# A change to a kernel

A Trainium2 kernel in raw Bass. Each change is traced through the code before it is run; then its result is given, and at the end why.

## The inputs

From the reference program:

~~~python
D_MODEL = 1024
BATCH = 1
SEQ = 512
DEPTH = 1
HEAD_DIM = 64
GROUP_WIDTH = D_MODEL // 4
MIX_WIDTH = 4 * GROUP_WIDTH
N_GROUP_HEADS = GROUP_WIDTH // HEAD_DIM
SHORT_CONV_K = 3
DSWA_CONFIGS = ((128, 1), (512, 4), (2048, 16))
POOL_WINDOWS = (2, 4, 8, 16)
POOL_GROUP = GROUP_WIDTH // len(POOL_WINDOWS)
ROPE_THETA = 500000.0
ROPE_DIM = HEAD_DIM // 4
Q_BLOCK = 128
MEM_LEN = 256
XA_HEADS = 4
XA_HEAD_DIM = D_MODEL // XA_HEADS
D_FF = ((8 * D_MODEL // 3 + 127) // 128) * 128
FFN_CONV_K = 3
RMS_EPS = 1e-6
NEG_INF = -1e30
FORGET_BIAS_INIT = 3.0
N_IN = 3 * GROUP_WIDTH + 3 * GROUP_WIDTH + 3 * GROUP_WIDTH + N_GROUP_HEADS + GROUP_WIDTH
N_MIXERS = 2
N_HYENA_LAYERS = (DEPTH + N_MIXERS - 1) // N_MIXERS
N_NA_LAYERS = DEPTH // N_MIXERS
GRID_W = 64
HY_SHORT_CONV = 3
HY_EMB_DIM = 33
HY_N_BANDS = (HY_EMB_DIM - 1) // 2
HY_FILTER_WIDTH = 64
HY_FAST_DECAY_PCT = 0.3
HY_SLOW_DECAY_PCT = 1.5
HY_DECAY_TARGET = 1e-2
NA_HEADS = 16
NA_KH = 8
NA_KW = 16
def setup_inputs(seed=0):
    out = dict(first_inputs(seed))
    for name, value in second_inputs(seed + 1).items():
        if name != "x":
            out[name + "_2"] = value
    return out
def setup_inputs(seed=0):
    import zlib
    import numpy as np
    out = dict(_drawn_inputs(seed))
    spreads = {}
    factors = {'b_forget': 64.0,
     'pool_scale': 5.553,
     'g_xa': 8.0,
     'g_mem': 8.0,
     'g_ffn': 3.406,
     'norm_mix_2': 3.19,
     'norm_ffn_2': 13.656,
     'norm_final_2': 23.158,
     'hy_b_in_2': 3.112,
     'hy_conv_b_2': 3.36,
     'hy_f_b1_2': 8.0,
     'hy_f_b2_2': 8.0,
     'hy_f_b3_2': 8.0,
     'hy_f_freq_2': 8.0,
     'hy_b_out_2': 27.577}
    for name, (base, spread) in spreads.items():
        noise = np.random.default_rng([zlib.crc32(name.encode()), seed]).standard_normal(out[name].shape)
        drawn = base * np.exp(spread * noise) if base else spread * noise
        out[name] = __import__('jax').numpy.asarray(drawn.astype(out[name].dtype))
    for name, factor in factors.items():
        out[name] = (out[name] * factor).astype(out[name].dtype)
    return out
~~~

## The kernel

This version passes the check below. Parts that the changes do not touch are left out, as marked.

~~~python
from contextlib import ExitStack
import concourse.bass as bass
import numpy as np
from concourse import mybir
F32 = mybir.dt.float32
F32R = mybir.dt.float32r
I32 = mybir.dt.int32
ACT = mybir.ActivationFunctionType
ALU = mybir.AluOpType
AX = mybir.AxisListType
P = 128
D = 1024
T = 512
M = 256
KT = D // P
NT = T // P
# ... lines 17 to 60 left out
VEC = {}
# ... lines 62 to 69 left out
JOBS = ["norm", "gates", "mlp0", "norm_mem", "rot0", "rot1", "mlp1", "rot2", "rot3", "mlp2", "vt0", "vt1", "c_tok", "c_row",
        "vt2", "vt3", "pool0", "pool1"]
JOB = {name: j for j, name in enumerate(JOBS)}
# ... lines 73 to 78 left out
def program(nc, a):
    with ExitStack() as ctx:
        base = 16512
        def at(name, shape, dt, offset):
            return nc.alloc_sbuf_tensor_at(name, shape, dt, offset=base + offset)
        def sem(name):
            return ctx.enter_context(nc.semaphore(name))
        KB = 1024
        h = at("h", [P, KT, T], F32, 0)
        op_hi = [at("opA_hi", [P, KT, T], F32R, 16 * KB), at("opB_hi", [P, KT, T], F32R, 48 * KB)]
# ... lines 89 to 95 left out
        vecs = at("vecs", [P, VECS], F32, o); o += 4 * ((VECS + 7) // 8 * 8)
        ident = at("ident", [P, P], F32, o); o += 512
# ... lines 98 to 103 stand in the diff
        sq = at("sq", [P, 2, T], F32, o)
        scores = at("scores", [P, 3 * T], F32, o); o += 4096
        mean_at = o
        mean = at("mean", [P, T], F32, o)
# ... lines 108 to 116 left out
        c_neg = at("c_neg", [P, 4, 4], F32, o); o += 64
# ... lines 118 to 121 left out
        c1 = (o + 127) // 128 * 128
        qk = at("qk", [P, 8, T], F32, c1)
        v_mem = at("v_mem", [P, 2, D], F32, c1)
        v_tok = at("v_tok", [P, NT, T], F32, c1 + 16 * KB)
        mg_hi = at("mg_hi", [P, KT, M], F32R, c1 + 24 * KB)
        mg_lo = at("mg_lo", [P, KT, M], F32R, c1 + 32 * KB)
        xq = at("xq", [P, KT, T], F32, c1 + 24 * KB)
# ... lines 129 to 135 stand in the diff
        mlp_x = at("mlp_x", [P, M], F32, c1 + 28 * KB)
        mlp_k = at("mlp_k", [P, M], F32, c1 + 29 * KB)
        mlp_h = [at("mlp_h0", [P, M], F32, c1 + 30 * KB), at("mlp_h1", [P, M], F32, c1 + 31 * KB),
                 at("mlp_h2", [P, M], F32, 0)]
        mlp_w = at("mlp_w", [P, 3, 64], F32, c1 + 32 * KB)
        mlp_b = at("mlp_b", [P, 4], F32, c1 + 32 * KB + 768)
# ... lines 142 to 162 left out
        sc_y = at("sc_y", [P, 2, T], F32, 64 * KB)
        tri = at("tri", [P, T], F32, 12 * KB)
# ... lines 165 to 175 stand in the diff
        mid_row_g = at("mid_row_g", [1, 4, P], F32, rstd_at)
        f_out = at("f_out", [P, 2, T], F32, 4 * KB)
# ... lines 178 to 184 stand in the diff
        x0_feat = at("x0_feat", [P, KT, T], F32, c1 + 34 * KB)
        g_spec = [scores[:, 0:2 * T].rearrange("p (a t) -> p a t", a=2), at("g_spec1", [P, 2, T], F32, c1 + 9 * KB)[:],
                  at("g_spec2", [P, 2, T], F32, c1 + 13 * KB)[:]]
        spec = at("spec", [P, 2, 4, T], F32, c1 + 50 * KB)
        eo_feat = at("eo_feat", [P, KT, T], F32, c1 + 50 * KB)
        nyq = at("nyq", [P, 2, P], F32R, c1 + 17 * KB)
        ones_r = at("ones_r", [P, P], F32R, c1 + 8320)
        mid_row = at("mid_row", [1, 4, P], F32, c1 + 42 * KB)
        hy_val_feat = at("hy_val_feat", [P, 4, T], F32, c1)
        sq_next = at("sq_next", [P, 2, T], F32, c1 + 44 * KB)
        acc_next = at("acc_next", [P, T], F32, c1 + 48 * KB)
        ps = ctx.enter_context(nc.psum_tensor("ps", [P, 8, T], F32))
        g_dram = nc.dram_tensor("g_dram", [2, 4, P, 2 * T], F32, kind="Internal").ap()
        c_dram = nc.dram_tensor("c_dram", [4, T], F32, kind="Internal").ap()
# ... lines 199 to 201 left out
        tri_in, pool_in, mask_in, diag_in, x_again = (sem(n) for n in (
            "tri_in", "pool_in", "mask_in", "diag_in", "x_again"))
# ... lines 204 to 206 left out
        g_fwd_in, g_mid_in, g_patched = sem("g_fwd_in"), sem("g_mid_in"), sem("g_patched")
# ... lines 208 to 211 left out
        norm_sum, norm_mean, norm_root, norm_rstd = sem("norm_sum"), sem("norm_mean"), sem("norm_root"), sem("norm_rstd")
        misc_done, late_read = sem("misc_done"), sem("late_read")
        misc_read = [sem("misc_read6"), sem("misc_read7")]
        raw_copied, v_copied, q_read, p_read, sc_copied, s_read, m_read = (sem(n) for n in (
# ... lines 216 to 219 left out
        rope_arg, rope_sin, rope_mul, roped, patched = (sem(n) for n in ("rope_arg", "rope_sin", "rope_mul", "roped", "patched"))
        gate_z, gate_exp, gate_log, gate_ready = (sem(n) for n in ("gate_z", "gate_exp", "gate_log", "gate_ready"))
        sc_mul, sc_tap, sc_out, pooled, squared_rstd = (sem(n) for n in ("sc_mul", "sc_tap", "sc_out", "pooled", "squared_rstd"))
        mix_hi, mix_lo = sem("mix_hi"), sem("mix_lo")
        mem_hi, mem_lo, mem_sq, mem_sum = sem("mem_hi"), sem("mem_lo"), sem("mem_sq"), sem("mem_sum")
        qk_done, masked, exped, probs_ready, transposed, pt_ready, pv_done, pv_hi, pv_lo = (sem(n) for n in (
            "qk_done", "masked", "exped", "probs_ready", "transposed", "pt_ready", "pv_done", "pv_hi", "pv_lo"))
        c_stored, c_keys_in, biased = sem("c_stored"), [sem("c_keys_in0"), sem("c_keys_in1")], sem("biased")
# ... lines 228 to 230 left out
        token0_done, token0_kept, token0_size = (sem(n) for n in ("token0_done", "token0_kept", "token0_size"))
        decay_abs, fnorm_done, fnorm_read, g_done, g_re, g_im = (sem(n) for n in (
            "decay_abs", "fnorm_done", "fnorm_read", "g_done", "g_re", "g_im"))
# ... lines 234 to 247 left out
            "fs_done", "fs_read", "inv_done", "inv_read", "pn_done", "skipped"))
        block = ctx.enter_context(nc.Block())
# ... lines 250 to 264 stand in the diff
                self.eng, self.counter, self.n, self.origin = eng, counter, 0, None
            def link(self, ins):
# ... lines 267 to 274 left out
        def load_filter(queue, half):
            cols = slice(half * T, (half + 1) * T)
            for rows in (slice(0, 64), slice(64, P)):
                queue.dma_start(f_out[rows], a["f_out"][:, :, cols]).then_inc(late_in[half], 16)
            queue.dma_start(decay[:], a["decay"][:, :, cols]).then_inc(late_in[half], 16)
        @block.sync
        def _(sp):
# ... lines 282 to 297 left out
            sp.wait_ge(s_read, 4)
# ... lines 299 to 338 left out
        def _(pool):
# ... lines 340 to 349 left out
            pool.wait_ge(misc_done, JOB["gates"] + 1)
# ... lines 351 to 353 left out
            pool.dma_start(pool_w[:], a["pool_w"]).then_inc(pool_in, 16)
            pool.dma_start(diag[:], a["masks"][1, :, T - P:T]).then_inc(diag_in, 16)
# ... lines 356 to 379 stand in the diff
                for kind in kinds:
                    one, other, op = ((e0, e1, ALU.add), (o0, o1, ALU.subtract), (e0, e1, ALU.subtract), (o0, o1, ALU.add))[kind]
                    nc.gpsimd.tensor_tensor(eo_gen[half][:, 2 * kind + n, :], one, other, op).then_inc(gen_fold, 1)
            for t in range(8):
                half, n, d = t // 4, t // 2 % 2, t % 2
# ... lines 385 to 393 stand in the diff
                pool.wait_ge(gen_taps, 2 * t + 2)
# ... lines 395 to 397 left out
                if d:
# ... lines 399 to 406 stand in the diff
            pool.wait_ge(token0_done, 2)
            pool.wait_ge(masked, 32)
            pool.wait_ge(biased, 16)
            pool.wait_ge(token0_size, 2)
            pool.dma_start(h[:], a["x_t"]).then_inc(x_again, 16)
            for t in range(8):
                pool.wait_ge(g_re, t + 1 + t // 4 + 1)
                pool.wait_ge(g_im, t + 1)
                pool.dma_start(g_dram[t // 4, t % 4], g_stage[t % 2].rearrange("p a t -> p (a t)")).then_inc(g_out[t % 2], 16)
            pool.wait_ge(pv_done, 48)
# ... lines 417 to 428 left out
            pool.wait_ge(norm_rstd, 5)
# ... lines 430 to 443 left out
        def _(act):
            A = nc.scalar
            def split_hi(m, p, first=False, past_fold=False, used=None):
# ... lines 447 to 451 left out
                A.copy(w_hi[:, p, :], raw[:, p, :]).then_inc(hi_ready, 1)
# ... lines 453 to 456 left out
            def root(i, width=T):
                act.wait_ge(norm_mean, i + 1 - (i > 5))
                A.activation(mean[:, 0:width], mean[:, 0:width], ACT.Sqrt).then_inc(norm_root, 1)
# ... lines 460 to 463 left out
            A.copy(w_hi[:, 0, 0:CHUNK], raw[:, 0, 0:CHUNK]).then_inc(hi_first, 1)
            act.wait_ge(vecs_in, 16)
            for k in range(KT):
                act.wait_ge(x_in[k // 2], 16)
                A.activation(op_hi[0][:, k, :], h[:, k, :], ACT.Copy, scale=vec("g_mix", k)).then_inc(next_hi, 1)
            act.wait_ge(raw_in[0], 16)
            A.copy(w_hi[:, 0, CHUNK:], raw[:, 0, CHUNK:]).then_inc(hi_ready, 1)
# ... lines 471 to 477 left out
            def raw_copy(c):
                n = ROPE_CHUNKS.index(c)
                act.wait_ge(chunk_done, c + 1)
                if n >= 2:
                    act.wait_ge(misc_done, JOB[f"rot{n - 2}"] + 1)
                A.copy(rope_raw[:, n % 2, :], ps[:, IN_BANK[c], :]).then_inc(raw_copied, 1)
            def v_copy(c):
                n = V_CHUNKS.index(c)
                act.wait_ge(chunk_done, c + 1)
                if n >= 2:
                    act.wait_ge(misc_done, JOB["vt1"] + 1)
                A.copy(v_raw[:, n % 2, :], ps[:, IN_BANK[c], :]).then_inc(v_copied, 1)
            def job_bank(name):
                j = JOB[name]
                act.wait_ge(misc_done, j + 1)
# ... lines 493 to 506 left out
            A.copy(gate_part[:], ps[:, 5, :]).then_inc(gate_copied, 1)
# ... lines 508 to 527 left out
            A.activation(gate_tmp[:, 2, :], gate_tmp[:, 1, :], ACT.Ln, bias=1.0).then_inc(gate_log, 1)
# ... lines 529 to 541 left out
            act.wait_ge(misc_done, JOB["mlp2"] + 1)
# ... lines 543 to 546 left out
            act.wait_ge(norm_rstd, 1)
            act.wait_ge(misc_done, JOB["gates"] + 1)
            A.activation(rstd2[:], rstd[:], ACT.Square).then_inc(squared_rstd, 1)
            def exp_unit(u):
                act.wait_ge(masked, u + 1)
                A.activation(unit_scores(u), unit_scores(u), ACT.Exp, scale=-1.0,
# ... lines 553 to 575 stand in the diff
                    act.wait_ge(late_in[half], 48)
                    A.activation(decay[:], decay[:], ACT.Abs).then_inc(decay_abs, 1)
# ... lines 578 to 580 left out
                for w in range(2):
                    A.activation(eo_gen[half][:, 4 * w + 2 * d + n, :], decay[:, d, :], ACT.Exp, scale=vec("neg_t", 4 * w + n)
                                 ).then_inc(gen_exp, 1)
# ... lines 584 to 596 stand in the diff
                    act.wait_ge(gen_taps, 2 * t + w + 1)
                    A.activation(ps[:, 2 + w, :], eo_gen[half][:, 4 * w + 2 * d + n, :], ACT.Abs).then_inc(tap_size, 1)
            exp_unit(0)
            for u in range(32):
                i = u - 16
                if u in SPLITS:
# ... lines 603 to 614 stand in the diff
                    t = u // 8
                    act.wait_ge(chunk_done, 15 + 2 * t)
                    if t:
                        act.wait_ge(sc_mul, t)
                    A.copy(sc_c[:], ps[:, IN_BANK[14 + 2 * t], :]).then_inc(sc_copied, 1)
                if u in (8, 9):
                    out, _ = job_bank(f"pool{u - 8}")
                    A.activation(op_hi[1][:, u - 2, :], out, ACT.Copy, scale=vec("pool_scale", u - 8)).then_inc(mix_hi, 1)
                if u in (8, 12):
                    t = u // 12
                    act.wait_ge(sc_mul, t + 1)
                    if t == 0:
# ... lines 627 to 633 stand in the diff
                        A.copy(op_hi[1][:, t, :], sc_y[:, t, :]).then_inc(mix_hi, 1)
                if i >= 0 and i % 2 == 0:
# ... lines 636 to 638 left out
                if i == 7:
                    act.wait_ge(gen_done, 8)
                    act.wait_ge(gen_exp, 8)
                    load_filter(act, 1)
# ... lines 643 to 649 left out
            copy_transposed(31, T)
# ... lines 651 to 653 left out
            for q in range(2):
                rows = g_fwd[0:1, q * CHUNK:(q + 1) * CHUNK].rearrange("p (j r n c) -> p j r n c", j=2, r=2, n=2)
                A.copy(rows[:, :, q, 0, :], mid_row_g[:, 2 * q:2 * q + 2, :]).then_inc(g_patched, 1)
                if q:
# ... lines 658 to 664 stand in the diff
                if t >= 2:
                    act.wait_ge(g_out[t % 2], 16 * (t // 2))
                A.copy(g_stage[t % 2][:, 1, :], ps[:, 2 * (t % 2) + 1, :]).then_inc(g_im, 1)
            def tail(first, gname, dst, isq, iop):
                for k in range(KT):
# ... lines 670 to 674 left out
                    if gname:
                        scale = gvec_first[:, k:k + 1] if gname == "gvec_first" else vec(gname, k)
                        A.activation(op_hi[dst][:, k, :], h[:, k, :], ACT.Copy, scale=scale).then_inc(next_hi, 1)
# ... lines 678 to 686 left out
            def exp_x(u):
                act.wait_ge(masked, 32 + u + 1)
                A.activation(unit_scores(32 + u), ps[:, 4 + u % 2, 0:M], ACT.Exp, scale=-1.0,
                             bias=low[:, u:u + 1], accum_out=total[:, u:u + 1]).then_inc(exped, 1)
# ... lines 691 to 693 left out
            for u in range(18):
# ... lines 695 to 698 left out
                if u >= 2:
                    v = u - 2
                    act.wait_ge(pv_done, 32 + v + 1)
                    A.copy(op_hi[1][:, 2 * (v // 4):2 * (v // 4) + 2, (v % 4) * P:(v % 4 + 1) * P],
                           ps[:, 7, 0:M].rearrange("p (a t) -> p a t", a=2)).then_inc(pv_hi, 1)
# ... lines 704 to 745 left out
            def fwd_hi():
# ... lines 747 to 749 left out
                A.copy(nyq[:, :, 0], raw[:, 0, 2 * P:4 * P:P]).then_inc(fwd_patched, 1)
# ... lines 751 to 757 left out
                A.copy(w_hi[:, 0, :], raw[:, 0, :]).then_inc(hi_ready, 1)
# ... lines 759 to 762 left out
            def hy_taps(i, p):
# ... lines 764 to 769 left out
                for j in range(2):
                    f = 4 * i + (2 * p + j)
                    act.wait_ge(bank_read, 4 * m + (2 * p + j + 1))
                    A.activation(z_pad[:, p, j, 1:1 + T], z_pad[:, p, j, 1:1 + T], ACT.Identity,
                                 bias=vecs[:, bass.ds(f + VEC["hy_b_in"], 1)]).then_inc(hz_bias, 1)
                    act.wait_ge(hz_bias, f + 1)
                    A.activation(conv[:, p, j, :], z_pad[:, p, j, 1:1 + T], ACT.Identity,
                                 scale=vecs[:, bass.ds(f + (VEC["hy_conv"] + 24), 1)],
                                 bias=vecs[:, bass.ds(f + VEC["hy_conv_b"], 1)]).then_inc(hz_tap, 1)
# ... lines 779 to 782 left out
            for q in range(4):
                hy_taps(4 + q // 2, q % 2)
                for n in (2 * q, 2 * q + 1):
                    act.wait_ge(st_done, n + 1)
                    A.copy(op_hi[1][:, n, :], ps[:, 4 + n % 4, :]).then_inc(st_hi, 1)
            def row_zero_products(half):
                act.wait_ge(spec_sum, 8 * half + 2)
                for f in range(2):
                    A.copy(y_spec[half][0:1, f, :], spec[0:1, 0, f, :]).then_inc(row_zero, 1)
# ... lines 792 to 826 left out
            act.wait_ge(norm_rstd, 6)
# ... lines 828 to 835 left out
        def _(dve):
# ... lines 837 to 848 left out
            def evac(c, out, scale=None, width=T, bank=None):
                product(c)
                bank = c % 4 if bank is None else bank
                if scale is None:
                    return V.tensor_tensor(out, ps[:, bank, 0:width], rstd[:, 0:width], ALU.mult).then_inc(bank_read, 1)
                return V.scalar_tensor_tensor(out, ps[:, bank, 0:width], scale, rstd[:, 0:width], ALU.mult,
                                              ALU.mult).then_inc(bank_read, 1)
            def job_bank(name):
                j = JOB[name]
                dve.wait_ge(misc_done, j + 1)
                return ps[:, 6 + j % 2 if j < EARLY_JOBS else 3, :], misc_read[j % 2] if j < EARLY_JOBS else late_read
            def finish_norm(i, src, width=T):
                V.tensor_scalar(mean[:, 0:width], src, 1.0 / D, EPS, ALU.mult, ALU.add).then_inc(norm_mean, 1)
                dve.wait_ge(norm_root, i + 1)
                V.reciprocal(rstd[:, 0:width], mean[:, 0:width]).then_inc(norm_rstd, 1)
                dve.wait_ge(norm_rstd, i + 1 - (i > 5))
# ... lines 865 to 877 left out
            for k in range(KT):
# ... lines 879 to 881 left out
                V.tensor_tensor(acc[:], acc[:], sq[:, k % 2, :], ALU.add).then_inc(summed, 1)
# ... lines 883 to 889 left out
            V.tensor_copy(vec("neg_t", NT)[0:1], vec("neg_t", HALF // P)[0:1]).then_inc(patched, 1)
            split_pair(2)
            bank, read = job_bank("norm")
            V.tensor_scalar(mean[:], bank, 1.0 / D, EPS, ALU.mult, ALU.add).then_inc(norm_mean, 1)
# ... lines 894 to 896 left out
            V.reciprocal(rstd[:], mean[:]).then_inc(norm_rstd, 1)
            dve.wait_ge(norm_rstd, 1)
# ... lines 899 to 916 left out
            bank, read = job_bank("gates")
            V.tensor_scalar(rstd_tok[:], bank[:, 16:20], 1.0 / D, EPS, ALU.mult, ALU.add).then_inc(gate_z, 1)
            S.link(V.tensor_copy(gate_tmp[:, 0, :], bank[:, 0:16]))
            V.engine_nop().then_inc(read, 1)
            S.link(V.memset(acc[:], 0.0))
            for r in range(4):
                dve.wait_ge(mem_sq, r + 1)
                V.tensor_tensor(acc[:], acc[:], sq[:, r % 2, :], ALU.add).then_inc(mem_sum, 1)
                dve.wait_ge(mem_sum, r + 1)
            V.tensor_tensor(acc[:, 0:M], acc[:, 0:M], acc[:, M:2 * M], ALU.add).then_inc(mem_sum, 1)
            def mlp_args(layer):
                bank, read = job_bank(f"mlp{layer}")
                if layer > 0:
                    dve.wait_ge(mlp_sin, layer)
                V.tensor_scalar(mlp_x[:], bank[:, 0:M], mlp_b[:, layer:layer + 1], mlp_b[:, 3:4], ALU.add, ALU.mult).then_inc(read, 1)
# ... lines 932 to 935 left out
            S.link(V.reciprocal(rstd_tok[:], rstd_tok[:]))
            for i in range(NT):
# ... lines 938 to 944 left out
            bank, read = job_bank("norm_mem")
            V.tensor_scalar(mean[:, 0:M + 2], bank[:, 0:M + 2], 1.0 / D, EPS, ALU.mult, ALU.add).then_inc(norm_mean, 1)
            dve.wait_ge(norm_mean, 2)
# ... lines 948 to 954 stand in the diff
                V.scalar_tensor_tensor(qk[:, tile, :], ps[:, IN_BANK[c], :], -0.125 if n % 4 < 2 else 1.0, cos_t[:], ALU.mult,
                                       ALU.mult).then_inc(q_read, 1)
            def rope_sin_part(n):
                bank, read = job_bank(f"rot{n}")
                if n >= 2:
                    dve.wait_ge(roped, n - 1)
                V.scalar_tensor_tensor(rope_tmp[:, n % 2, :], bank, -0.125 if n % 4 < 2 else 1.0, sin_t[:], ALU.mult,
# ... lines 962 to 964 left out
                V.tensor_tensor(qk[:, n, :], qk[:, n, :], rope_tmp[:, n % 2, :], ALU.add).then_inc(roped, 1)
# ... lines 966 to 993 left out
            bank, read = job_bank("c_tok")
            V.tensor_scalar(c_neg[:].rearrange("p i h -> p (i h)"), bank[:, 0:16], -1.0, None, ALU.mult).then_inc(read, 1)
            bank, read = job_bank("c_row")
            V.tensor_scalar(c_row[:], bank[0:4, :], -1.0, None, ALU.mult).then_inc(read, 1)
            split_pair(6)
            for k in range(KT):
# ... lines 1000 to 1005 stand in the diff
                s, i = UNITS[u]
# ... lines 1007 to 1019 stand in the diff
                dve.wait_ge(exped, u + 1)
                S.link(V.reciprocal(inv_total[:, v:v + 1], total[:, v:v + 1]))
# ... lines 1022 to 1037 left out
            def window_means(j):
# ... lines 1039 to 1041 left out
                V.tensor_tensor(pool_a[:, j, 16:32], pool_b[:, j, 0:16], pool_x[:, j, 16:32], ALU.subtract).then_inc(pooled, 1)
            def pool_lo(j):
                bank, read = job_bank(f"pool{j}")
                dve.wait_ge(mix_hi, j + 1)
                V.scalar_tensor_tensor(op_lo[1][:, 6 + j, :], bank, vec("pool_scale", j), op_hi[1][:, 6 + j, :].bitcast(F32),
# ... lines 1047 to 1049 left out
            def sc_product(t):
# ... lines 1051 to 1054 left out
                V.tensor_tensor(sc_m[:, t, 2:2 + T], ps[:, IN_BANK[15 + 2 * t], :], sc_c[:], ALU.mult).then_inc(s_read, 1)
                dve.wait_ge(s_read, t + 1)
                dve.wait_ge(squared_rstd, 1)
                V.tensor_tensor(sc_m[:, t, 2:2 + T], sc_m[:, t, 2:2 + T], rstd2[:], ALU.mult).then_inc(sc_mul, 1)
                dve.wait_ge(sc_mul, t + 1)
# ... lines 1060 to 1066 left out
            def sc_gate(t):
                product(18 + t)
                V.tensor_tensor(sc_y[:, t, :], sc_y[:, t, :], ps[:, IN_BANK[18 + t], :], ALU.mult).then_inc(s_read, 1)
                dve.wait_ge(s_read, 3 + t)
                V.engine_nop().then_inc(sc_out, 1)
            def filter_taps(t):
                half, n, d = t // 4, t // 2 % 2, t % 2
                for w in range(2):
                    slot = eo_gen[half][:, 4 * w + 2 * d + n, :]
                    dve.wait_ge(gen_done, 2 * t + w + 1)
                    dve.wait_ge(gen_exp, 2 * t + w + 1)
# ... lines 1078 to 1084 stand in the diff
                    dve.wait_ge(tap_size, 2 * t + w + 1)
                    V.tensor_tensor(acc[:], acc[:], ps[:, 2 + w, :], ALU.add).then_inc(size_sum, 1)
                    dve.wait_ge(size_sum, 2 * t + w + 1)
            def filter_size(half):
                dve.wait_ge(fnorm_done, half + 1)
                sums = ps[:, 6, 0:4] if half else ps[:, 0, M:M + 4]
                V.reciprocal(filter_norm[:, 4 * half:4 * half + 4], sums).then_inc(fnorm_read, 1)
            def mem_tile(i):
                product(20 + i)
                if i < 8:
                    V.tensor_tensor(k_mem[:, i, :], ps[:, i % 2, 0:M], rstd_mem[:], ALU.mult).then_inc(m_read, 1)
                else:
                    hd, b = (i - 8) // 2, i % 2
                    V.tensor_scalar(v_mem[:, b, hd * M:(hd + 1) * M], ps[:, b, 0:M], rstd_mem_tok[:, b:b + 1], None,
                                    ALU.mult).then_inc(m_read, 1)
            dve.wait_ge(norm_rstd, 2)
            mask_unit(0)
            for u in range(32):
# ... lines 1103 to 1122 left out
                if u == 17:
                    for t in range(2):
# ... lines 1125 to 1134 stand in the diff
                    mem_tile(i)
                if i == 9:
                    filter_size(0)
                    S.link(V.memset(acc[:], 0.0))
# ... lines 1139 to 1143 left out
            dve.wait_ge(pv_hi, 4)
            lo_part(op_lo[1][:, 5, :], ps[:, 7, :], op_hi[1][:, 5, :]).then_inc(pv_lo, 1)
            for t in range(8):
                dve.wait_ge(g_done, t + 1)
                dve.wait_ge(token0_kept, 2 * (t // 4) + 1)
                if t >= 2:
                    dve.wait_ge(g_out[t % 2], 16 * (t // 2))
                stage, row = g_stage[t % 2], g_token0[t // 4]
# ... lines 1152 to 1164 left out
            def tail(first, gname, dst, isq, iop, bias_name=None):
                S.link(V.memset(acc[:], 0.0))
                for k in range(KT):
# ... lines 1168 to 1184 left out
                    V.tensor_tensor(acc[:], acc[:], sq[:, k % 2, :], ALU.add).then_inc(summed, 1)
# ... lines 1186 to 1205 left out
            def lowest(u):
                dve.wait_ge(qk_done, 32 + u + 1)
                V.tensor_reduce(low[:, u:u + 1], ps[:, 4 + u % 2, 0:M], AX.X, ALU.min).then_inc(masked, 1)
# ... lines 1209 to 1211 left out
            for u in range(18):
# ... lines 1213 to 1216 left out
                if u >= 2:
                    v = u - 2
                    dve.wait_ge(pv_hi, 4 + v + 1)
                    lo_part(op_lo[1][:, 2 * (v // 4):2 * (v // 4) + 2, (v % 4) * P:(v % 4 + 1) * P],
                            ps[:, 7, 0:M].rearrange("p (a t) -> p a t", a=2),
                            op_hi[1][:, 2 * (v // 4):2 * (v // 4) + 2, (v % 4) * P:(v % 4 + 1) * P]).then_inc(pv_lo, 1)
# ... lines 1223 to 1236 left out
            def conv_up(section, count, base_tiles, done):
                with dve.Fori(0, count // 2) as i:
                    S.start(i, 6)
                    for p in range(2):
# ... lines 1241 to 1261 left out
                        lo_part(op_lo[1][:, bass.ds(2 * i + p, 1), :].rearrange("p a t -> p (a t)"), conv[:, p, 0, :],
                                op_hi[1][:, bass.ds(2 * i + p, 1), :].rearrange("p a t -> p (a t)")).then_inc(act_lo, 1)
# ... lines 1264 to 1399 left out
        def _(pe):
# ... lines 1401 to 1449 left out
            def norm_matmul(isq, bank=7):
                pe.wait_ge(summed, 8 * isq + 8)
                W.matmul(ps[:, bank, :], ones[:], acc[:], start=True, stop=True).then_inc(norm_sum, 1)
# ... lines 1453 to 1480 left out
            def mlp(layer):
# ... lines 1482 to 1493 left out
                last.then_inc(misc_done, 1)
            def rotate(n):
                out = job_bank(f"rot{n}")
                pe.wait_ge(raw_copied, n + 1)
                W.matmul(out, rot[:], rope_raw[:, n % 2, :], start=True, stop=True).then_inc(misc_done, 1)
            def transpose_v(m, b):
# ... lines 1500 to 1507 left out
                last.then_inc(misc_done, 1)
# ... lines 1509 to 1512 left out
            W.matmul(job_bank("norm"), ones[:], acc[:], start=True, stop=True).then_inc(misc_done, 1)
# ... lines 1514 to 1520 left out
            bank = job_bank("gates")
# ... lines 1522 to 1525 left out
            last.then_inc(misc_done, 1)
# ... lines 1527 to 1533 left out
            last.then_inc(misc_done, 1)
# ... lines 1535 to 1550 left out
            W.matmul(out[:, 0:16], ones[:], log_before[:].rearrange("p i h -> p (i h)"), start=False, stop=True).then_inc(misc_done, 1)
# ... lines 1552 to 1554 left out
            for i in range(NT):
                last = W.transpose(out[0:4, i * P:(i + 1) * P], c_neg[:, i, :], ident[:])
            last.then_inc(misc_done, 1)
            in_chunk(10)
            in_chunk(11)
            def qk_unit(u):
                s, i = UNITS[u]
                b = 64 * (s % 2)
                tile = 4 * (s // 4) + (s % 4) // 2
                n = (i + 1) * P
                if u < 2:
                    pe.wait_ge(v_copied, 3 - u)
                else:
# ... lines 1568 to 1574 stand in the diff
            def transpose_unit(u, n_blocks):
                pe.wait_ge(probs_ready, u + 1)
                if u:
                    pe.wait_ge(pt_ready, u)
                for kb in range(n_blocks):
                    last = W.transpose(ps[:, 6, kb * P:(kb + 1) * P], unit_scores(u)[:, kb * P:(kb + 1) * P], ident[:])
                last.then_inc(transposed, 1)
            def pv_unit(u):
                s, i = UNITS[u]
# ... lines 1584 to 1590 left out
                last.then_inc(pv_done, 1)
            def mem_chunk(i):
# ... lines 1593 to 1595 left out
                if i == 0:
                    pe.wait_ge(mem_lo, KT)
                if i < 2:
                    pe.wait_ge(s_read, 2 + i)
# ... lines 1600 to 1603 left out
                if i < 8:
                    chunk(g % 2, i % 2, (mg_hi, mg_lo), ps[:, i % 2, 0:M]).then_inc(chunk_done, 1)
                    return
                out = ps[:, i % 2, 0:M].rearrange("p (j f) -> p j f", j=2)
# ... lines 1608 to 1616 left out
            def filter_taps(t):
                half, n, d = t // 4, t // 2 % 2, t % 2
                if t == 0:
                    pe.wait_ge(s_read, 4)
# ... lines 1621 to 1627 stand in the diff
                    rows = slice(64 * w, 64 * w + 64)
                    W.matmul(ps[:, 2 + w, :], mlp_h[2][rows, n * P:(n + 1) * P], f_out[rows, d, :], start=True,
                             stop=True).then_inc(gen_done, 1)
            def filter_size(half):
                pe.wait_ge(size_sum, 8 * half + 8)
                pe.wait_ge(*((pt_ready, 32) if half else (m_read, 9)))
                pe.wait_ge(token0_size, half + 1)
                out = ps[:, 6, 0:4] if half else ps[:, 0, M:M + 4]
                for t in range(4):
                    last = W.matmul(out[:, t:t + 1], acc[:, t * P:(t + 1) * P], ones[:, 0:1], start=True, stop=True,
                                    skip_group_check=True)
                last.then_inc(fnorm_done, 1)
            qk_unit(0)
# ... lines 1641 to 1652 stand in the diff
                    transpose_v(1, u - 2)
                if u in (8, 9):
                    out = job_bank(f"pool{u - 8}")
                    pe.wait_ge(pool_in, 16)
                    pe.wait_ge(pooled, u - 7)
                    W.matmul(out, pool_w[:, u - 8, :], pool_a[:, u - 8, 16:16 + T], start=True, stop=True).then_inc(misc_done, 1)
                if u:
# ... lines 1660 to 1666 stand in the diff
                    filter_taps(i // 2)
                if u == 15:
# ... lines 1669 to 1672 left out
            pe.wait_ge(masked, 31)
            token0_product(1)
            transpose_unit(31, NT)
            pv_unit(30)
            pv_unit(31)
            def filter_spectrum(t):
                half, j = t // 4, t % 4
                bank = 2 * (t % 2)
                if t == 0:
                    pe.wait_ge(m_read, 16)
                    pe.wait_ge(g_patched, 4)
# ... lines 1684 to 1691 left out
                for r in range(2):
                    kind = (0 if r == 0 else 1) if even else (3 if r == 0 else 2)
                    for k in range(2):
                        at_w = (4 * j + 2 * r + k) * P
                        last = W.matmul(ps[:, bank + r, :], g_fwd[:, at_w:at_w + P], eo_gen[half][:, 2 * kind + k, :], start=(k == 0),
# ... lines 1697 to 1734 left out
            def x_pv(u):
# ... lines 1736 to 1745 left out
                last.then_inc(pv_done, 1)
# ... lines 1747 to 1779 left out
            for q in range(4):
                g = FIRST["hy_in"] + 8 + q
                pair_ready(g)
                for j in range(2):
# ... lines 1784 to 1788 left out
                    pe.wait_ge(norm_rstd, 5)
# ... lines 1790 to 1822 left out
            def inverse(half):
                y = y_spec[half]
                for c in range(4):
                    cs = slice(c * P, (c + 1) * P)
                    bank = ps[:, 4 + c, :]
# ... lines 1828 to 1931 left out
    def take(w, tiles, n_k=KT):
        chunks.extend(chunk_of(w, i, n_k) for i in tiles)
    def forward(tiles=range(4)):
# ... lines 1935 to 1985 left out
        at = 64 * (i % 2)
# ... lines 1987 to 2009 left out
~~~

## The check

Each version is built for the chip and then run in the instruction-level simulator with its race detector on. The run must end, and the outputs must be finite and agree with the reference within bounds. A version can fail by a data race, a semaphore race, a deadlock, NaN or inf, wrong values, a read of memory that it has not written, or a refusal by the build. The simulator fills memory that was never written with NaN and refuses most reads of bytes that still belong to an earlier tile.

## Change 1, to the kernel above

~~~diff
--- before.py
+++ after.py
@@ -98,6 +98,7 @@
         ones = at("ones", [P, P], F32, o); o += 512
         rstd_at = o
         rstd = at("rstd", [P, T], F32, o); o += 2048
+        acc_at = o
         acc = at("acc", [P, T], F32, o)
         nyq_row = at("nyq_row", [1, HALF + 1], F32, o); o += 2048
         sq_at = o
@@ -129,7 +130,7 @@
         g_fwd = at("g_fwd", [P, 2 * CHUNK], F32, c1 + 8 * KB)
         k_mem = at("k_mem", [P, KT, M], F32, c1 + 40 * KB)
         mem_raw = at("mem_raw", [P, KT, M], F32, 72 * KB)
-        rstd_mem = at("rstd_mem", [P, M], F32, mean_at + KB)
+        rstd_mem = at("rstd_mem", [P, M], F32, c1 + 47 * KB)
         e0 = c1 + 40 * KB
         c2 = c1 + 48 * KB
         feat = at("feat", [33, 2 * T], F32, c1 + 24 * KB)
@@ -165,11 +166,12 @@
         c_row = at("c_row", [4, T], F32, 14 * KB)
         probs_t = at("probs_t", [P, 2, T], F32, c2)
         mask = at("mask", [P, T], F32, c2 + 4 * KB)
-        g_token0 = [at("g_token0_0", [P, T], F32, c2 + 4 * KB), at("g_token0_1", [P, T], F32, c2 + 6 * KB)]
+        g_token0 = [at("g_token0_0", [P, T], F32, 12 * KB), at("g_token0_1", [P, T], F32, c2 + 6 * KB)]
         diag = at("diag", [P, P], F32, 2 * KB)
-        c_keys = [at("c_keys0", [P, T], F32, c2 + 6 * KB), at("c_keys1", [P, T], F32, 14 * KB)]
+        c_keys = [at("c_keys0", [P, T], F32, 54 * KB), at("c_keys1", [P, T], F32, 70 * KB),
+                  at("c_keys2", [P, T], F32, c2 + 6 * KB), at("c_keys3", [P, T], F32, 14 * KB)]
         c_diag = [at("c_diag0", [P, T], F32, 58 * KB), at("c_diag1", [P, T], F32, 74 * KB)]
-        bias = at("bias", [P, T], F32, c2 + 8 * KB)
+        bias = [at("bias0", [P, T], F32, acc_at), at("bias1", [P, T], F32, c2 + 8 * KB)]
         gen = at("gen", [P, 4, T], F32, c2 + 10 * KB)
         g_stage = [at("g_stage0", [P, 2, T], F32, sq_at), at("g_stage1", [P, 2, T], F32, c2)]
         eo_gen = [at("eo_gen0", [P, KT, T], F32, 16 * KB), at("eo_gen1", [P, KT, T], F32, 32 * KB)]
@@ -178,7 +180,6 @@
         decay = at("decay", [P, 2, T], F32, 8 * KB)
         nyq_alt = at("nyq_alt", [1, HALF + 2], F32R, rstd_at)
         y_nyq = [at("y_nyq0", [1, 2, T], F32R, c1 + 13 * KB), at("y_nyq1", [1, 2, T], F32R, sq_at)]
-        token0_row = at("token0_row", [1, T], F32, 12 * KB)
         z_pad = at("z_pad", [P, 2, 2, 520], F32, c1)
         conv = at("conv", [P, 2, 2, T], F32, c1 + 9 * KB)
         s_feat = at("s_feat", [P, KT, T], F32, c1 + 18 * KB)
@@ -250,15 +251,16 @@
         def vec(name, i=0, n=1):
             return vecs[:, VEC[name] + i:VEC[name] + i + n]
         F_PAIR, I_PAIR = FIRST["fold_fwd"], FIRST["fold_inv"]
-        UNITS = [(s, i) for s in range(8) for i in range(NT)]
-        SCORE_AT = [0, P, 3 * P, 6 * P]
+        UNITS = [(s, i) for pair in (0, 4, 2, 6) for i in range(NT) for s in (pair, pair + 1)]
+        GATED = {u: n for n, u in enumerate(u for u in range(32) if UNITS[u][0] >= 4)}
+        OUT_TILES = (2, 4, 3, 5)
         SPLITS = {u: 7 + u // 4 for u in (0, 4, 8, 12)} | {u: 11 + (u - 16) // 2 for u in range(16, 32, 2)}
         XQ_TURNS = {0: 8, 1: 9, 2: 10, 3: 11, 4: 12, 5: 13, 7: 14, 8: 15}
         XO_TURNS = {10: ((0, 0, 3),), 11: ((0, 3, 4), (1, 0, 2)), 12: ((1, 2, 4),), 13: ((2, 0, 3),),
                     14: ((0, 4, 6),), 15: ((1, 4, 6),), 16: ((2, 3, 4), (3, 0, 1)), 17: ((3, 1, 4),)}
         XO_ENDS = ((0, 6, 8), (1, 6, 8), (2, 4, 8), (3, 4, 8))
         def unit_scores(u):
-            start, tiles = (SCORE_AT[u % 4], u % 4 + 1) if u < 32 else (M * (u % 4), M // P)
+            start, tiles = (T * (u % 3), UNITS[u][1] + 1) if u < 32 else (M * (u % 4), M // P)
             return scores[:, start:start + tiles * P]
         class Steps:
             def __init__(self, eng, counter):
@@ -356,24 +358,28 @@
             pool.wait_ge(rope_arg, 2)
             pool.dma_start(mask[:], a["masks"][0]).then_inc(mask_in, 16)
             def load_keys(head):
-                pool.dma_start(c_keys[head % 2][:], c_dram[head:head + 1, :].to_broadcast([P, T])).then_inc(c_keys_in[head % 2], 16)
+                pool.dma_start(c_keys[head][:], c_dram[head:head + 1, :].to_broadcast([P, T])).then_inc(c_keys_in[head % 2], 16)
             pool.wait_ge(misc_read[1], JOB["c_row"] // 2 + 1)
             pool.dma_start(c_dram, c_row[:]).then_inc(c_stored, 16)
-            pool.wait_ge(pooled, 2)
-            pool.wait_ge(misc_done, len(JOBS))
             pool.wait_ge(c_stored, 16)
             load_keys(0)
+            pool.wait_ge(roped, 4)
             load_keys(1)
-            pool.wait_ge(sc_mul, 2)
-            load_filter(pool, 0)
             def diagonal_keys(head):
                 pool.wait_ge(c_keys_in[head % 2], 16 * (head // 2 + 1))
                 nc.gpsimd.tensor_tensor(c_diag[head % 2][:].rearrange("p (i t) -> p i t", i=NT),
-                                        c_keys[head % 2][:].rearrange("p (i t) -> p i t", i=NT),
+                                        c_keys[head][:].rearrange("p (i t) -> p i t", i=NT),
                                         diag[:].unsqueeze(1).to_broadcast([P, NT, P]), ALU.add).then_inc(c_diag_made[head % 2], 1)
             pool.wait_ge(diag_in, 16)
             diagonal_keys(0)
+            pool.wait_ge(mem_lo, KT)
             diagonal_keys(1)
+            pool.wait_ge(pooled, 2)
+            pool.wait_ge(misc_done, len(JOBS))
+            load_keys(2)
+            load_keys(3)
+            pool.wait_ge(sc_mul, 2)
+            load_filter(pool, 0)
             def fold(t, kinds):
                 half, n = t // 4, t // 2 % 2
                 e0, o0, e1, o1 = (gen[:, i, :] for i in range(4))
@@ -385,9 +391,10 @@
                 eo = eo_gen[half]
                 if t < 7:
                     pool.wait_ge(lo_ready, 13 + t)
-                if t in (0, 2):
-                    pool.wait_ge(biased, 4 + 2 * t)
-                    load_keys(2 + t // 2)
+                if t == 0:
+                    pool.wait_ge(biased, 8)
+                    diagonal_keys(2)
+                    diagonal_keys(3)
                 if d == 0 and t:
                     fold(t - 1, (2, 3))
                     pool.wait_ge(gen_fold, 2 * t)
@@ -399,8 +406,6 @@
                     pool.wait_ge(gen_sum, 2 * t + 2)
                     pool.wait_ge(tap_size, 2 * t + 2)
                     fold(t, (0, 1))
-                if t in (1, 3):
-                    diagonal_keys(2 + t // 2)
             fold(7, (2, 3))
             pool.wait_ge(gen_exp, 16)
             pool.wait_ge(gen_done, 16)
@@ -553,23 +558,26 @@
                              bias=low[:, u:u + 1], accum_out=total[:, u:u + 1]).then_inc(exped, 1)
             def bias_unit(u):
                 s, i = UNITS[u]
+                keys, out = c_keys[s - 4], bias[s // 6]
                 if i == 0:
                     act.wait_ge(c_diag_made[s % 2], (s - 4) // 2 + 1)
                     act.wait_ge(c_keys_in[s % 2], 16 * ((s - 4) // 2 + 1))
-                if u > 16:
+                if u > 8:
                     act.wait_ge(masked, u)
                 if i:
-                    A.activation(bias[:, 0:i * P], c_keys[s % 2][:, 0:i * P], ACT.Identity, bias=c_neg[:, i, s - 4:s - 3])
-                A.activation(bias[:, i * P:(i + 1) * P], c_diag[s % 2][:, i * P:(i + 1) * P], ACT.Identity,
+                    A.activation(out[:, 0:i * P], keys[:, 0:i * P], ACT.Identity, bias=c_neg[:, i, s - 4:s - 3])
+                A.activation(out[:, i * P:(i + 1) * P], c_diag[s % 2][:, i * P:(i + 1) * P], ACT.Identity,
                              bias=c_neg[:, i, s - 4:s - 3]).then_inc(biased, 1)
             def copy_transposed(u, width):
                 act.wait_ge(transposed, u + 1)
                 if u >= 2:
                     act.wait_ge(pv_done, u - 1)
                 A.copy(probs_t[:, u % 2, 0:width], ps[:, 6, 0:width]).then_inc(pt_ready, 1)
-            def out_tile(t):
-                act.wait_ge(pv_done, 8 * (t - 1))
-                A.copy(op_hi[1][:, t, :], ps[:, 7, :]).then_inc(pv_hi, 1)
+            def out_tile(n):
+                act.wait_ge(pv_done, 8 * (n + 1))
+                if n == 2:
+                    act.wait_ge(biased, 8)
+                A.copy(op_hi[1][:, OUT_TILES[n], :], ps[:, 7, :]).then_inc(pv_hi, 1)
             def decays(t):
                 half, n, d = t // 4, t // 2 % 2, t % 2
                 if t % 4 == 0:
@@ -584,13 +592,11 @@
             def keep_token0(half):
                 act.wait_ge(token0_done, half + 1)
                 if half:
-                    act.wait_ge(biased, 12)
-                    act.wait_ge(token0_size, 1)
-                else:
-                    act.wait_ge(masked, 16)
+                    act.wait_ge(biased, 15)
                 bank = ps[:, 4 if half else 3, :]
                 A.copy(g_token0[half][:], bank).then_inc(token0_kept, 1)
-                A.activation(token0_row[:], bank[0:1], ACT.Abs).then_inc(token0_kept, 1)
+                act.wait_ge(token0_kept, 2 * half + 1)
+                A.activation(bank[0:1], bank[0:1], ACT.Abs).then_inc(token0_kept, 1)
             def tap_sizes(t):
                 half, n, d = t // 4, t // 2 % 2, t % 2
                 for w in range(2):
@@ -603,12 +609,12 @@
                     split_pair(SPLITS[u])
                 if u + 1 < 32:
                     exp_unit(u + 1)
-                if 16 <= u + 2 < 32:
+                if u + 2 in GATED:
                     bias_unit(u + 2)
                 if u == 16:
                     keep_token0(0)
                 if u:
-                    copy_transposed(u - 1, ((u - 1) % 4 + 1) * P)
+                    copy_transposed(u - 1, (UNITS[u - 1][1] + 1) * P)
                 if u in (2, 3):
                     v_tokens(1, u - 2)
                 if u in (6, 10):
@@ -627,7 +633,7 @@
                         act.wait_ge(misc_done, JOB["vt3"] + 1)
                     A.activation(sc_y[:, t, :], sc_m[:, t, 2:2 + T], ACT.Copy, scale=vec("sconv", 2 * 2 + t)).then_inc(sc_tap, 1)
                 if u in (9, 17, 25):
-                    out_tile(2 + (u - 9) // 8)
+                    out_tile((u - 9) // 8)
                 if u == 16:
                     for t in range(2):
                         act.wait_ge(sc_out, t + 1)
@@ -658,7 +664,7 @@
                     for j in range(2):
                         A.activation(rows[:, j, 0, 0, :], ones[0:1, :], ACT.Copy, scale=0.0).then_inc(g_patched, 1)
             act.wait_ge(biased, 16)
-            out_tile(5)
+            out_tile(3)
             split_pair(19)
             for t in range(8):
                 act.wait_ge(g_done, t + 1)
@@ -948,7 +954,6 @@
             V.engine_nop().then_inc(read, 1)
             dve.wait_ge(norm_root, 2)
             S.link(V.reciprocal(rstd_mem_tok[:], mean[:, M:M + 2]))
-            V.reciprocal(rstd_mem[:], mean[:, 0:M]).then_inc(norm_rstd, 1)
             def rope_cos(n):
                 c, tile = ROPE_CHUNKS[n], n
                 dve.wait_ge(raw_copied, n + 1)
@@ -1000,6 +1005,7 @@
                 dve.wait_ge(mem_hi, k + 1)
                 V.scalar_tensor_tensor(mg_lo[:, k, :], mem_raw[:, k, :], vec("g_mem", k), mg_hi[:, k, :].bitcast(F32),
                                        ALU.mult, ALU.subtract).then_inc(mem_lo, 1)
+            V.reciprocal(rstd_mem[:], mean[:, 0:M]).then_inc(norm_rstd, 1)
             plain(6)
             plain(7)
             def mask_unit(u):
@@ -1007,13 +1013,13 @@
                 n = (i + 1) * P
                 strip = mask[:, (3 - i) * P:T]
                 if s >= 4:
-                    dve.wait_ge(biased, u - 15)
-                    strip = bias[:, 0:n]
+                    dve.wait_ge(biased, GATED[u] + 1)
+                    strip = bias[s // 6][:, 0:n]
                 if u == 0:
                     dve.wait_ge(mask_in, 16)
                 dve.wait_ge(qk_done, u + 1)
-                if u >= 4:
-                    dve.wait_ge(transposed, u - 3)
+                if u >= 3:
+                    dve.wait_ge(transposed, u - 2)
                 V.tensor_tensor_reduce(unit_scores(u), ps[:, 4 + u % 2, 0:n], strip, 1.0, 3e38, ALU.add, ALU.min,
                                        low[:, u:u + 1]).then_inc(masked, 1)
             def normalise(u, v):
@@ -1078,7 +1084,7 @@
                     V.tensor_tensor(slot, ps[:, 2 + w, :], slot, ALU.mult).then_inc(gen_taps, 1)
             def add_token0(half):
                 dve.wait_ge(token0_kept, 2 * half + 2)
-                V.tensor_tensor(acc[0:1, :], acc[0:1, :], token0_row[:], ALU.add).then_inc(token0_size, 1)
+                V.tensor_tensor(acc[0:1, :], acc[0:1, :], ps[0:1, 4 if half else 3, :], ALU.add).then_inc(token0_size, 1)
                 dve.wait_ge(token0_size, half + 1)
             def add_sizes(t):
                 for w in range(2):
@@ -1125,10 +1131,12 @@
                         dve.wait_ge(mix_hi, 3 + t)
                         lo_part(op_lo[1][:, t, :], sc_y[:, t, :], op_hi[1][:, t, :]).then_inc(mix_lo, 1)
                 if u in (9, 17, 25):
-                    t = 2 + (u - 9) // 8
-                    dve.wait_ge(pv_hi, t - 1)
+                    n = (u - 9) // 8
+                    t = OUT_TILES[n]
+                    dve.wait_ge(pv_hi, n + 1)
                     lo_part(op_lo[1][:, t, :], ps[:, 7, :], op_hi[1][:, t, :]).then_inc(pv_lo, 1)
                 if i == 0:
+                    dve.wait_ge(masked, 16)
                     S.link(V.memset(acc[:], 0.0))
                     add_token0(0)
                 if i >= 0:
@@ -1568,7 +1576,7 @@
                     pe.wait_ge(masked, u - 1)
                 if u == 0:
                     pe.wait_ge(roped, 4)
-                if u == 16:
+                if u == 8:
                     pe.wait_ge(q_read, 8)
                 W.matmul(ps[:, 4 + u % 2, 0:n], qk[b:b + 64, tile, i * P:(i + 1) * P], qk[b:b + 64, tile + 2, 0:n],
                          start=True, stop=True).then_inc(qk_done, 1)
@@ -1621,7 +1629,7 @@
                 else:
                     pe.wait_ge(size_sum, 2 * t)
                 if t == 0:
-                    pe.wait_ge(token0_kept, 2)
+                    pe.wait_ge(token0_size, 1)
                 if t == 4:
                     pe.wait_ge(late_in[1], 48)
                 for w in range(2):
@@ -1641,12 +1649,13 @@
             qk_unit(1)
             for u in range(32):
                 i = u - 16
-                if u + 2 < 32:
-                    qk_unit(u + 2)
                 if i < 0:
                     in_chunk(12 + u // 2, range(4 * (u % 2), 4 * (u % 2) + 4))
                 else:
                     mem_chunk(i)
+                if u % 2 == 0 and u + 2 < 32:
+                    qk_unit(u + 2)
+                    qk_unit(u + 3)
                 if i == 9:
                     filter_size(0)
                 if u in (2, 3):
@@ -1660,7 +1669,7 @@
                     if u == 1:
                         pe.wait_ge(misc_read[0], EARLY_JOBS // 2)
                         pe.wait_ge(misc_read[1], EARLY_JOBS // 2)
-                    transpose_unit(u - 1, (u - 1) % 4 + 1)
+                    transpose_unit(u - 1, UNITS[u - 1][1] + 1)
                 if u >= 2:
                     pv_unit(u - 2)
                 if i >= 0 and i % 2 == 0:
~~~

### Trace

**Step 1. Hunks in order.**
- `acc_at` names the offset of `acc`.
- `rstd_mem` moves from `mean_at + KB` to `c1 + 47 * KB`.
- `g_token0_0` moves from `c2 + 4 * KB` to `12 * KB`; `c_keys` becomes four buffers (54 KB, 70 KB, c2+6 KB, 14 KB); `bias` becomes two (`acc_at`, c2+8 KB).
- `token0_row` goes.
- `UNITS` is reordered by head pairs 0, 4, 2, 6; `GATED` and `OUT_TILES` are new; scores use three slots of T.
- Pool: key loads and `diagonal_keys` move earlier; heads 2 and 3 follow at t == 0.
- ACT: `bias_unit`, `out_tile`, and `keep_token0`, which now does Abs in place in PSUM.
- DVE: the `rstd_mem` reciprocal moves; `mask_unit` waits change; `add_token0` reads PSUM; a `masked` wait precedes the memset of `acc`.
- PE: `q_read` wait at u == 8, `token0_size` before filter taps, and `qk_unit` issued in pairs after the chunk.

**Step 2. Unit order.** u 0..7 are heads 0,1; 8..15 heads 4,5; 16..23 heads 2,3; 24..31 heads 6,7, with i = (u % 8)//2. `GATED` maps 8..15 to 0..7 and 24..31 to 8..15. Unit 8 waits `biased` 1, unit 15 waits 8, unit 24 waits 9, unit 31 waits 16. ACT issues `bias_unit` in that same order, so the counts agree.

**Step 3. Score slots.** Are slots reused too soon? Unit 3 waits `transposed` 1 (unit 0), unit 17 waits 15 (unit 14), unit 31 waits 29 (unit 28). Each is the unit three earlier, in the same slot. Slot 2 lies on `mean`, since `o += 4096` leaves the third 2 KB there. The reciprocal reading `mean` increments `norm_rstd`, and `dve.wait_ge(norm_rstd, 2)` stands before `mask_unit(0)`. That closes the slot 2 write.

**Step 4. rstd_mem.** c1+47 KB is k_mem tile 7 (40 + 7). `mem_tile(7)` reads `rstd_mem` and writes `k_mem[:, 7, :]` at identical addresses, element for element, and later tiles use `rstd_mem_tok`. Other tenants of that KB before u = 16 are on omitted lines.

**Step 5. bias0 on acc.** Units 8..15 use it. For u > 8, `act.wait_ge(masked, u)` protects the previous strip. DVE reuses `acc` only after `dve.wait_ge(masked, 16)`, which covers unit 15's read. The first write follows `c_diag_made`; head 5's comes after `mem_lo`, but head 4's can precede it. The norm_mem matmul that read `acc` is ahead of `qk_unit` 0 on PE, and ACT has waited on masked units by then. This reuse is ordered.

**Step 6. Keys and diagonals.** c_keys0 and c_keys1 lie on op_hi[1] and op_lo[1] tile 3. `out_tile(2)` writes tile 3 after `biased` 8, and the DVE low part follows `pv_hi` 3. c_diag1 at 74 KB lies in `mem_raw`, so `mem_lo` is waited for. The second `diagonal_keys` writes follow `biased` 8. c_keys2 becomes g_token0_1 after `biased` 15, and head 6's last unit is u = 30, gated index 14, so 15 is exact. Earlier occupants of 70 KB are on omitted lines.

**Step 7. PE pairing.** At even loop u, `qk_unit(u + 3)` waits `masked` u+2, that is unit u+1. That unit's slot needs `transposed` u-1, meaning unit u-2, which PE transposed in loop u-1. At u = 16: masked 18 needs unit 17, which needs unit 14 transposed in loop 15. No cycle appears on the printed lines. Units u and u+1 write banks 4 and 5, so their row groups never share a bank.

v_mem covers qk tiles 0..3. Its first write is at i = 8, u = 24, after units 16..23 have used tiles 1 and 3.

**Step 8. Token 0 row in PSUM.** Half 0: copy gives `token0_kept` 1, ACT waits 1, Abs gives 2, and DVE waits 2 before reading bank 3. PE's first filter taps, which write bank 3, wait `token0_size` 1. Half 1 counts 3 and 4 on bank 4. One PSUM and one SBUF tensor input is legal, as the Trainium skill's PSUM page allows a VectorE instruction at most one tensor input from PSUM.

**Step 9. g_token0_0 at 12 KB: how long must it live?** `h = at("h", [P, KT, T], F32, 0)` spans 8 × 2 KB, offsets 0 to 16 KB. The new buffer is 12..14 KB, which is h tile 6. ACT writes it at u = 16 in `keep_token0(0)`. The DVE output loop takes `stage, row = g_stage[t % 2], g_token0[t // 4]`, so t = 0..3 use `g_token0[0]`, long after the unit loop. The arithmetic that uses `row` is omitted, but the row is fetched for nothing else.

Meanwhile Pool runs: `token0_done` 2, `masked` 32, `biased` 16, `token0_size` 2, then `pool.dma_start(h[:], a["x_t"]).then_inc(x_again, 16)`. This writes all 16 KB. Does any of those waits imply that DVE has finished with `row` for t = 3? `token0_done`, `masked` and `biased` come from the unit loop and the token product. `token0_size` 2 comes from `add_token0(1)`.

**Step 10. Could a hidden position of `add_token0(1)` rescue this?** It would have to sit after DVE's t = 3. At t = 2, however, DVE waits `g_out[0]` ≥ 16. That increment comes only from Pool's `g_dram` stores, issued after the h load, which itself waits `token0_size` 2. Had `add_token0(1)` followed t = 2, the parts would be waiting on each other. So `token0_size` 2 must come before the t = 2 row, and the h load is issued before DVE uses `g_token0[0]` for t = 2 and t = 3.

The removed `token0_row` at 12 KB needed protection only until its size sum, which `token0_size` 2 gave. The old `g_token0_0` at c2+4 KB was outside h. The longer life at 12 KB has no matching wait.

**Step 11. What follows from the overlap.** The g_out wait concerns a different transfer. The Trainium skill's DMA page says transfers through one issuing engine are not ordered to completion, and only the full semaphore count shows that data landed. `x_again` is not waited on in the printed head of that loop. The DMA write of 12..14 KB and the DVE reads of the same bytes that come before any `g_out` wait are therefore unordered. Even if an omitted line ordered the reads after the load, the bytes would hold x instead of the token-0 row.

**Step 12. Weighing.** The h reload over `g_token0_0` is the certain fault: issued before the t = 2 read on every schedule, with nothing printed protecting the bytes. The race detector is expected to name it first; wrong values would be the second form. Omitted tenants of 70 KB and c1+47 KB remain smaller, unproven risks. The forecast is a data race between the x reload and DVE's reading of `g_token0[0]`.

Verdict before the run: it fails with a data race (chance of passing: 5 in 100).

### Result

The version failed with a data race.

~~~text
RaceCondition: Single-core race (core 0)
READ(g_token0_0_127) without proper synchronization with prior op WRITE(h_49) that updates x_again to 16, but this READ only waited on x_again >= 0. The prior op is SDMA packets on SWDGE queue 0 (qPoolDynamic) engines 0,1,2,3,4,5,6,7,8,9,10,11,12,13,14,15 (#22 on engine 0).
Prior Instruction I-593 :  PL DMACopy wait:S[token0_size]>=2 out=[dt.float32@h_49_set:[[4096, 128], [1, 4096]]] in=[dt.float32@x_t_dram_set:[[4096, 128], [1, 4096]]] queue=qPoolDynamic mode=Copy oob_is_err=True cce_op=AluOpType.bypass single_packet=False ant_dge_precooked=False  update:S[x_again]+=16
Current Instruction I-3159 : DVE TensorTensor wait:S[token0_kept]>=1 out=[dt.float32@g_stage0_139_set:[[1024, 128], [1, 512]]] in=[dt.float32@ps_set:[[4096, 128], [1, 512]], dt.float32@g_token0_0_127_set:[[512, 128], [1, 512]]] op=AluOpType.add  update:S[g_re]++1
~~~

## Trying a fix

Steps 9 to 12 found this: `WRITE(h_49)`, updating `x_again` to 16 after `token0_size` 2, meets the `g_token0_0` read that updates `g_re`. The load must follow the fourth row's read, so it moves behind Pool's `g_re` 5 wait; the old offset still holds `mask`.

~~~diff
--- before.py
+++ after.py
@@ -414,9 +414,10 @@
             pool.wait_ge(biased, 16)
             pool.wait_ge(token0_size, 2)
-            pool.dma_start(h[:], a["x_t"]).then_inc(x_again, 16)
             for t in range(8):
                 pool.wait_ge(g_re, t + 1 + t // 4 + 1)
                 pool.wait_ge(g_im, t + 1)
                 pool.dma_start(g_dram[t // 4, t % 4], g_stage[t % 2].rearrange("p a t -> p (a t)")).then_inc(g_out[t % 2], 16)
+                if t == 3:
+                    pool.dma_start(h[:], a["x_t"]).then_inc(x_again, 16)
             pool.wait_ge(pv_done, 48)
             nc.gpsimd.memset(nyq[:].bitcast(F32), 0.0).then_inc(nyq_cleared, 1)
~~~

At t = 3 Pool waits `g_re` 5, reached after DVE's last read of `g_token0[0]`, while all earlier waits stay in front of the load. DVE and ACT need only `g_out` inside this loop, so no cycle shows. The likely first reader of `x_again` is the tail, after the loop. The remaining risk is an omitted earlier wait on it, or a second fault among the moved buffers that this one hid. Chance of passing: 80 in 100.

The patched version passed the check.

The pass bears out the cause: with the load of `h` behind the `g_re` 5 wait, the fault is cured in the simulator; no chip ran it. That 5 covers the fourth row's read rests on omitted lines. "The load must follow" is too strong: a free place for the row would also do. "need only `g_out`" is false: DVE also has `dve.wait_ge(g_done, t + 1)`. Given up: the load's overlap with the first four rows.

## Why change 1 failed

The rule is from the code: where one buffer lies in another, each later write of the outer one that touches the inner one's bytes must be ordered after the inner one's last read. Before the change the row stood at `c2 + 4 * KB`, outside `h`, and `token0_size` 2 was enough for `token0_row`. A chip could be harmed too: the load is issued before the t = 2 read, so the row can hold x.

The trace in hindsight. Steps 9 and 10 decided it, and they hold: `h` covers 12 to 14 KB, and the t = 2 wait on `g_out[0]` ≥ 16 depends on a store issued after the reload. Step 1 is loose on heads 2 and 3: `load_keys(2)` and `load_keys(3)` stand before `load_filter(pool, 0)`, and only their `diagonal_keys` calls are at t == 0. The message confirms step 9's inference that `row` is read in the omitted arithmetic, and step 11's that no `x_again` wait stands before the read. The trace argued from t = 2 and t = 3; the read named belongs to an instruction that writes `g_stage0`, so t is even, likely 0, the same fault. Step 6's placing of `c_keys1` on op_lo[1] rests on an omitted line, as do the tenants of c1+47 KB. The patched version keeps those placements, and the simulator raised nothing there.

To carry over. When a buffer moves into another's bytes, order every later write of those bytes, a write through the enclosing tensor included, after its own last read, not only after the old tenant's. Here a whole-tensor reload by DMA was guarded, at 12 KB, only for the shorter-lived `token0_row`.
